# A change to a kernel

A Trainium2 kernel in Tile. Each change is traced through the code before it is run; then its result is given, and at the end why.

## The inputs

From the reference program:

~~~python
D_MODEL = 1024
BATCH = 1
SEQ = 1024
DEPTH = 1
MEM_LEN = 256
RMS_EPS = 1e-6
SB_HEADS = 16
SB_HEAD_DIM = 64
SB_WIDTH = SB_HEADS * SB_HEAD_DIM
SB_BLOCK = 128
SSM_EXPAND = 2
SSM_INNER = SSM_EXPAND * D_MODEL
SSM_HEAD_DIM = 64
SSM_HEADS = SSM_INNER // SSM_HEAD_DIM
SSM_GROUPS = 4
SSM_STATE = 128
SSM_CONV = 4
SSM_CHUNK = 128
SSM_CONV_DIM = SSM_INNER + 2 * SSM_GROUPS * SSM_STATE
XA_HEADS = 4
XA_HEAD_DIM = D_MODEL // XA_HEADS
FFN_HIDDEN = ((8 * D_MODEL + 767) // 768) * 256
IN_SIZES = (SB_WIDTH, SB_WIDTH, SB_WIDTH, SSM_INNER, SSM_CONV_DIM, SSM_HEADS, D_MODEL, D_MODEL)
IN_WIDTH = 3 * SB_WIDTH + SSM_INNER + SSM_CONV_DIM + SSM_HEADS + 2 * D_MODEL
kernel_name = "hybrid_stickbreak_ssd_gated_block"
_drawn_inputs = setup_inputs
def setup_inputs(seed: int = 0) -> dict:
    key = jax.random.key(seed)
    ks = jax.random.split(key, 32)
    f32 = jnp.float32
    def dense(k, shape, fan_in):
        return jax.random.normal(k, shape, f32) * (fan_in ** -0.5)
    def gain(k, shape):
        return 1.0 + 0.02 * jax.random.normal(k, shape, f32)
    dt0 = jnp.exp(jax.random.uniform(ks[5], (DEPTH, SSM_HEADS), f32,
                                     minval=math.log(1e-3), maxval=math.log(1e-1)))
    dt_bias = dt0 + jnp.log(-jnp.expm1(-dt0))
    a_log = jnp.log(jax.random.uniform(ks[6], (DEPTH, SSM_HEADS), f32, minval=1.0, maxval=16.0))
    return {
        "x": jax.random.normal(ks[0], (BATCH, SEQ, D_MODEL), f32),
        "mem": jax.random.normal(ks[1], (BATCH, MEM_LEN, D_MODEL), f32),
        "g_pre_mix": gain(ks[2], (DEPTH, D_MODEL)),
        "w_in": dense(ks[3], (DEPTH, D_MODEL, IN_WIDTH), D_MODEL),
        "conv_w": dense(ks[4], (DEPTH, SSM_CONV, SSM_CONV_DIM), SSM_CONV),
        "conv_b": 0.01 * jax.random.normal(ks[7], (DEPTH, SSM_CONV_DIM), f32),
        "dt_bias": dt_bias,
        "a_log": a_log,
        "d_skip": 1.0 + 0.1 * jax.random.normal(ks[8], (DEPTH, SSM_HEADS), f32),
        "g_ssm_norm": gain(ks[9], (DEPTH, SSM_INNER)),
        "w_br_att": dense(ks[10], (DEPTH, SB_WIDTH, D_MODEL), SB_WIDTH),
        "w_br_ssm": dense(ks[11], (DEPTH, SSM_INNER, D_MODEL), SSM_INNER),
        "w_mix_out": dense(ks[12], (DEPTH, D_MODEL, D_MODEL), D_MODEL),
        "g_post_mix": gain(ks[13], (DEPTH, D_MODEL)),
        "g_pre_xa": gain(ks[14], (DEPTH, D_MODEL)),
        "g_mem": gain(ks[15], (DEPTH, D_MODEL)),
        "w_xq": dense(ks[16], (DEPTH, D_MODEL, D_MODEL), D_MODEL),
        "w_xkv": dense(ks[17], (DEPTH, D_MODEL, 2 * D_MODEL), D_MODEL),
        "w_xo": dense(ks[18], (DEPTH, D_MODEL, D_MODEL), D_MODEL),
        "g_post_xa": gain(ks[19], (DEPTH, D_MODEL)),
        "g_pre_ffn": gain(ks[20], (DEPTH, D_MODEL)),
        "w_gu": dense(ks[21], (DEPTH, D_MODEL, 2 * FFN_HIDDEN), D_MODEL),
        "w_down": dense(ks[22], (DEPTH, FFN_HIDDEN, D_MODEL), FFN_HIDDEN),
        "g_post_ffn": gain(ks[23], (DEPTH, D_MODEL)),
    }
def setup_inputs(seed=0):
    import zlib
    import numpy as np
    out = dict(_drawn_inputs(seed))
    spreads = {}
    factors = {'conv_b': 6.044,
     'g_ssm_norm': 4.316,
     'g_post_mix': 3.446,
     'g_pre_xa': 4.465,
     'g_mem': 3.002,
     'g_post_xa': 12.957,
     'g_pre_ffn': 11.753,
     'g_post_ffn': 23.603}
    for name, (base, spread) in spreads.items():
        noise = np.random.default_rng([zlib.crc32(name.encode()), seed]).standard_normal(out[name].shape)
        drawn = base * np.exp(spread * noise) if base else spread * noise
        out[name] = __import__('jax').numpy.asarray(drawn.astype(out[name].dtype))
    for name, factor in factors.items():
        out[name] = (out[name] * factor).astype(out[name].dtype)
    return out
~~~

## The kernel

This version passes the check below. Parts that the changes do not touch are left out, as marked.

~~~python
from contextlib import ExitStack
import concourse.bass as bass
import concourse.tile as tile
from concourse import mybir
from concourse.masks import make_identity
from concourse._compat import with_exitstack
F32 = mybir.dt.float32
F32R = mybir.dt.float32r
BF16 = mybir.dt.bfloat16
AF = mybir.ActivationFunctionType
ALU = mybir.AluOpType
PSUM = bass.MemoryType.PSUM
DRAM = bass.MemoryType.DRAM
P = 128
S = 1024
D = 1024
KT = D // P
NCH = S // P
HALF = 512
EPS = 1e-6
C_Q, C_K, C_V, C_Z = 0, 1024, 2048, 3072
C_X, C_DT, C_GA = 5120, 8192, 8224
NH, HD = 16, 64
NG, GH = 4, 8
FFN = 2816
NF = FFN // P
ML = 256
@with_exitstack
def hybrid_block(ctx, tc, a, out, dbg=None):
    nc = tc.nc
    V, A, G, T = nc.vector, nc.scalar, nc.gpsimd, nc.tensor
    def pool(stack, name, bufs=1, space=None, side=None):
        kw = {} if space is None else {"space": space}
        if side is not None:
            kw["side"] = side
        if space is not DRAM:
            kw["reuse_waits"] = "tile"
        return stack.enter_context(tc.tile_pool(name=name, bufs=bufs, **kw))
    uid = [0]
    def mk(pl, shape, dt, tag, bufs=None):
        uid[0] += 1
        kw = {} if bufs is None else {"bufs": bufs}
        return pl.tile(shape, dt, tag=tag, name=f"{tag}_{uid[0]}", **kw)
    dram = pool(ctx, "scratch", 1, DRAM)
    def scr(name, shape, dt=F32):
        return dram.tile(shape, dt, tag=name, name=name)
    x_in, w_in = a["x"][0], a["w_in"][0]
    xs_d = [scr(f"xs_d{g}", [S, HALF]) for g in range(NG)]
    zs_d = scr("zs_d", [S, 2048])
# ... lines 50 to 52 left out
    v_d = [scr(f"v_d{i}", [S, 8 * P]) for i in range(2)]
    g_d = scr("g_d", [2 * D, S])
    o_d = scr("o_d", [D, S])
    acs_d = scr("acs_d", [32, S])
# ... lines 57 to 63 left out
    turn = [0]
    def hi_sb(o, i, eng=None):
        if eng is None:
            turn[0] += 1
            eng = "pa"[turn[0] % 2]
        if eng == "p":
            G.tensor_scalar(o, i, 1.0, 0.0, ALU.mult, ALU.add)
        elif eng == "v":
            V.tensor_copy(o, i)
        else:
            A.activation(o, i, AF.Copy)
    def lo_of(o, i, hi, eng=V):
        eng.tensor_tensor(o, i, hi.bitcast(F32), ALU.subtract)
    def mm3(ps, sh, sl, mh, ml, start, stop):
        T.matmul(ps, sh, mh, start=start, stop=False)
        T.matmul(ps, sh, ml, start=False, stop=False)
        T.matmul(ps, sl, mh, start=False, stop=stop)
    def load_split(wp, src, shape, rb=3, eng=None):
        raw = mk(wp, shape, F32, "wraw", bufs=rb)
        nc.sync.dma_start(raw, src)
        hi = mk(wp, shape, F32R, "whi")
        lo = mk(wp, shape, F32R, "wlo")
        hi_sb(hi, raw, eng)
        lo_of(lo, raw, hi)
        return hi, lo
    def colblock(w, c0, n=P):
        return w[:, c0:c0 + n].rearrange("(k p) f -> p k f", p=P)
    cp = pool(ctx, "const")
# ... lines 92 to 101 left out
    r0 = 0
    for nm, n in (("conv_b", 24),):
        nc.sync.dma_start(prm2[r0:r0 + n, :], a[nm][0].rearrange("(f p) -> f p", p=P))
        rows[nm] = r0
        r0 += n
    prmT = mk(cp, [P, 256], F32, "prmT")
    with tc.tile_pool(name="ps_prm", bufs=2, space=PSUM) as pp:
        for i, t in enumerate((prm1, prm2)):
            ps = mk(pp, [P, P], F32, "pprm")
            T.transpose(ps, t, ident)
            V.tensor_copy(prmT[:, i * P:(i + 1) * P], ps)
    pst0.close()
    def pcol(nm, k):
        c = P + rows[nm] + k
        return prmT[:, c:c + 1]
    def cw(t, f):
        return prmT[:, t * 24 + f:t * 24 + f + 1]
# ... lines 119 to 122 left out
    stats = pool(ctx, "stats", 16)
    def rstd_of(ms):
        r = mk(stats, [P, 1], F32, "rstd")
        G.tensor_scalar(r, ms, EPS, None, ALU.add)
        G.tensor_tensor(r, r, mhalf, ALU.pow)
        return r
    def pre_norm(psp, xt, yt, gbc, outs):
        ms = mk(stats, [P, 1], F32, "ms")
        A.activation(yt, xt, AF.Square, scale=D ** -0.5, accum_out=ms)
        V.scalar_tensor_tensor(yt, xt, rstd_of(ms), gbc, ALU.mult, ALU.mult)
        for kh, (hi, lo) in enumerate(outs):
            pt = mk(psp, [P, 4, P], F32, "tr")
            for k in range(4):
                T.transpose(pt[:, k, :], yt[:, (kh * 4 + k) * P:(kh * 4 + k + 1) * P], ident)
            A.activation(hi, pt, AF.Copy)
            V.tensor_tensor(lo, pt, hi.bitcast(F32), ALU.subtract)
    def load_gain(pl, nm):
        t = mk(pl, [P, D], F32, nm)
        nc.sync.dma_start(t, a[nm][0].partition_broadcast(P))
        return t
    def winograd_weights(rawp, sfp, swp, loads):
        r0 = mk(rawp, [P, 4, 2, P], F32, "wr")
        r1 = mk(rawp, [P, 4, 2, P], F32, "wr")
# ... lines 146 to 148 left out
        a11, a21, a12, a22 = r0[:, :, 0], r0[:, :, 1], r1[:, :, 0], r1[:, :, 1]
        s1, s2, s3, s4 = [mk(sfp, [P, 4, P], F32, "sf") for _ in range(4)]
        G.tensor_tensor(s1, a21, a22, ALU.add)
        G.tensor_tensor(s2, s1, a11, ALU.subtract)
        G.tensor_tensor(s3, a11, a21, ALU.subtract)
        G.tensor_tensor(s4, a12, s2, ALU.subtract)
        ws = []
        for t in (a11, s1, s2, a12, s3, s4, a22):
            w = mk(swp, [P, 4, P], F32R, "swh"), mk(swp, [P, 4, P], F32R, "swl")
            hi_sb(w[0], t, "a")
            lo_of(w[1], t, w[0])
            ws.append(w)
        return ws
    def acc3(ps, w, b, first, last):
        for k in range(4):
            T.matmul(ps, w[0][:, k, :], b[0][:, k, :], start=first and k == 0, stop=False, skip_group_check=True)
            T.matmul(ps, w[0][:, k, :], b[1][:, k, :], start=False, stop=False, skip_group_check=True)
            T.matmul(ps, w[1][:, k, :], b[0][:, k, :], start=False, stop=last and k == 3, skip_group_check=True)
    def winograd_pair(psp, ws, hb, y):
        wa11, ws1, ws2, wa12, ws3, ws4, wa22 = ws
        pa_, pc_ = mk(psp, [P, HALF], F32, "mm"), mk(psp, [P, HALF], F32, "mm")
        acc3(pa_, wa11, hb["b11"], True, False)
        A.activation(y[0][0], pa_, AF.Copy)
        acc3(pc_, ws1, hb["t1"], True, False)
        A.activation(y[1][1], pc_, AF.Copy)
        acc3(pa_, ws2, hb["t2"], False, False)
        A.activation(y[0][1], pa_, AF.Copy)
        pb_ = mk(psp, [P, HALF], F32, "mm")
        acc3(pb_, wa12, hb["b21"], True, True)
        V.tensor_tensor(y[0][0], y[0][0], pb_, ALU.add)
        acc3(pa_, ws3, hb["t3"], False, False)
        V.tensor_tensor(y[1][1], y[1][1], pa_, ALU.add)
        acc3(pc_, ws4, hb["b22"], False, True)
        V.tensor_tensor(y[0][1], y[0][1], pc_, ALU.add)
        acc3(pa_, wa22, hb["t4"], False, True)
        return pa_
    HB = ("b11", "b21", "b22", "t1")
    HT = ("t2", "t3", "t4")
    with ExitStack() as pa:
        hp_ = pool(pa, "hT")
        hb = {n: tuple(mk(hp_, [P, 4, HALF], F32R, n + s) for s in "hl") for n in HB}
        pa2 = ExitStack()
        hp2_ = pool(pa2, "hT2")
        hb.update({n: tuple(mk(hp2_, [P, 4, HALF], F32R, n + s) for s in "hl") for n in HT})
        with ExitStack() as p1:
            t4 = pool(p1, "t4x0", 4)
            tt = pool(p1, "tcomb", 4)
            bt = pool(p1, "b12t", 2)
            mp = pool(p1, "memp")
            mt4 = pool(p1, "t4mem", 2)
            wp = pool(p1, "w1", 2, side="right")
            psp = pool(p1, "ps1", 2, PSUM)
            gm = load_gain(mp, "g_mem")
            mh = mk(mp, [P, KT, ML], F32R, "mh")
            mlo = mk(mp, [P, KT, ML], F32R, "ml")
            def normed(src, gbc):
                xt = mk(t4, [P, D], F32, "x4")
                nc.sync.dma_start(xt, src)
                yt = mk(t4, [P, D], F32, "x4")
                ms = mk(stats, [P, 1], F32, "ms")
                A.activation(yt, xt, AF.Square, scale=D ** -0.5, accum_out=ms)
                V.scalar_tensor_tensor(yt, xt, rstd_of(ms), gbc, ALU.mult, ALU.mult)
                return yt
            def turned(yt, kh):
                pt = mk(psp, [P, 4, P], F32, "tr", bufs=4)
                for k in range(4):
                    T.transpose(pt[:, k, :], yt[:, (kh * 4 + k) * P:(kh * 4 + k + 1) * P], ident)
                return pt
            for m in range(2):
                yt = normed(a["mem"][0][m * P:(m + 1) * P, :], gm)
                for kh in range(2):
                    pt = turned(yt, kh)
                    ks, cs = slice(kh * 4, kh * 4 + 4), slice(m * P, (m + 1) * P)
                    A.activation(mh[:, ks, cs], pt, AF.Copy)
                    V.tensor_tensor(mlo[:, ks, cs], pt, mh[:, ks, cs].bitcast(F32), ALU.subtract)
            gx = load_gain(mp, "g_pre_mix")
            def chunk_pair(c):
                cs = slice(c * P, (c + 1) * P)
                ya, yb = [normed(x_in[i * P:(i + 1) * P, :], gx) for i in (c, c + 4)]
                x11, x21, x12, x22 = turned(ya, 0), turned(ya, 1), turned(yb, 0), turned(yb, 1)
                def put(nm, t):
                    hi, lo = (x[:, :, cs] for x in hb[nm])
                    A.activation(hi, t, AF.Copy)
                    V.tensor_tensor(lo, t, hi.bitcast(F32), ALU.subtract)
                put("b11", x11)
                bh = mk(bt, [P, 4, P], F32R, "b12")
                bl = mk(bt, [P, 4, P], F32R, "b12")
                A.activation(bh, x12, AF.Copy)
                V.tensor_tensor(bl, x12, bh.bitcast(F32), ALU.subtract)
                nc.sync.dma_start(hb_d[0][:, :, cs], bh.bitcast(F32))
                nc.sync.dma_start(hb_d[1][:, :, cs], bl.bitcast(F32))
                t1, t2, t3, t4_ = [mk(tt, [P, 4, P], F32, "tc") for _ in range(4)]
                A.activation(t1, x12, AF.Copy)
                V.tensor_tensor(t3, x22, t1, ALU.subtract)
                V.tensor_tensor(t1, t1, x11, ALU.subtract)
                put("b22", x22)
                V.tensor_tensor(t2, x22, t1, ALU.subtract)
                put("b21", x21)
                V.tensor_tensor(t4_, x21, t2, ALU.subtract)
                for nm, t in (("t1", t1), ("t3", t3), ("t2", t2), ("t4", t4_)):
                    put(nm, t)
            for f in range(KT):
                whi, wlo = load_split(wp, colblock(a["w_xkv"][0], f * P), [P, KT, P], 3)
                pk = mk(psp, [P, HALF], F32, "mm", bufs=4)
                for k in range(KT):
                    mm3(pk[:, :ML], whi[:, k, :], wlo[:, k, :], mh[:, k, :], mlo[:, k, :], k == 0, k == KT - 1)
                ko = mk(mt4, [P, HALF], F32, "ko")
                A.activation(ko[:, :ML], pk[:, :ML], AF.Copy)
                nc.sync.dma_start(kT_d[:, f, :], ko[:, :ML])
                if f % 2 == 1:
                    chunk_pair(f // 2)
            for n in range(2):
                pv = [mk(psp, [P, HALF], F32, "mm", bufs=4) for m in range(2)]
                for kk in range(4):
                    src = a["w_xkv"][0][kk * 256:(kk + 1) * 256, D + n * HALF:D + (n + 1) * HALF].rearrange("(k p) f -> p k f", p=P)
                    whi, wlo = [t.rearrange("p (k2 r) f -> p k2 (r f)", k2=2) for t in load_split(wp, src, [P, 2, HALF], 3)]
                    for m in range(2):
                        for k in range(2 * kk, 2 * kk + 2):
                            mm3(pv[m], mh[:, k, m * P:(m + 1) * P], mlo[:, k, m * P:(m + 1) * P], whi[:, k % 2, :], wlo[:, k % 2, :], k == 0, k == KT - 1)
                for m in range(2):
                    vo = mk(mt4, [P, HALF], F32, "ko")
                    A.activation(vo, pv[m], AF.Copy)
                    nc.sync.dma_start(vx_d[m * P:(m + 1) * P, n * HALF:(n + 1) * HALF], vo)
        with ExitStack() as p1:
# ... lines 273 to 275 left out
            op = pool(p1, "zo", 2)
            psp = pool(p1, "psz", 4, PSUM)
            def block(r0, c0):
                ts = []
                for j in range(2):
                    t = mk(rp, [P, 2, HALF], F32, "zr")
                    nc.sync.dma_start(t, w_in[r0 + j * 256:r0 + (j + 1) * 256, c0:c0 + HALF].rearrange("(k p) f -> p k f", p=P))
                    ts.append(t)
                return ts
            def put_z(c, i, x):
                sg = mk(op, [P, S], F32, "zo")[:, 0:HALF]
                A.activation(sg, x, AF.Sigmoid)
                V.tensor_tensor(sg, x, sg, ALU.mult)
                nc.sync.dma_start(zs_d[c * P:(c + 1) * P, i * HALF:(i + 1) * HALF], sg)
            def put_v(c, i, x):
                vt = mk(op, [P, 8, P], F32R, "zo")
                xv = x.rearrange("p (h d) -> p h d", d=HD)
                A.activation(vt[:, :, 0:HD], xv, AF.Copy)
                V.tensor_tensor(vt[:, :, HD:P], xv, vt[:, :, 0:HD].bitcast(F32), ALU.subtract)
                nc.sync.dma_start(v_d[i][c * P:(c + 1) * P, :], vt.rearrange("p h d -> p (h d)").bitcast(F32))
            def token_major(j, c0, put, i0):
                a11 = block(0, c0)
                a21 = block(0, c0 + HALF)
# ... lines 299 to 301 left out
                def both(fn):
                    for q in range(2):
                        fn(q)
                def product(ps, ts, nm, first, last):
                    for q in range(2):
                        for r in range(2):
# ... lines 308 to 318 left out
                def bank(x):
                    return [mk(psp, [P, HALF], F32, banks[x]) for _ in range(4)]
# ... lines 321 to 372 left out
        with ExitStack() as p1:
# ... lines 374 to 380 left out
            def adjacent(c0):
                def loads(r, kh):
                    yield r.rearrange("p k b f -> p k (b f)"), w_in[kh * 512:(kh + 1) * 512, c0:c0 + 2 * P].rearrange("(k p) f -> p k f", p=P)
                return loads
            pend = []
            def tail(f, acc):
                dst = xs_d[f // 4][:, (f % 4) * P:(f % 4 + 1) * P] if f < 16 else bt_d[f - 16]
                for half in range(2):
                    pt = mk(ps1, [P, HALF], F32, "tr")
                    for c in range(4):
                        cc = half * 4 + c
                        T.transpose(pt[:, c * P:(c + 1) * P], acc[:, cc * P:(cc + 1) * P], ident)
                    st = mk(t2, [P, HALF], F32, "b2")
                    A.activation(st, pt, AF.Copy)
                    nc.sync.dma_start(dst[half * HALF:(half + 1) * HALF].rearrange("(c p) f -> p c f", p=P),
                                      st.rearrange("p (c f) -> p c f", f=P))
            def conv(f, y):
                acc = mk(t4, [P, S], F32, "b4")
                A.activation(acc, y, AF.Identity, scale=cw(3, f), bias=pcol("conv_b", f))
                for sh in (1, 2, 3):
                    V.scalar_tensor_tensor(acc[:, sh:], y[:, :S - sh], cw(3 - sh, f), acc[:, sh:], ALU.mult, ALU.add)
                A.activation(y, acc, AF.Sigmoid)
                G.tensor_tensor(acc, acc, y, ALU.mult)
                if 16 <= f < 20:
# ... lines 405 to 407 left out
                else:
                    pend.append((f, acc))
            def gate(f, y):
                A.activation(y, y, AF.Sigmoid)
                nc.sync.dma_start(g_d[f * P:(f + 1) * P, :], y)
            def pair(c0, f, fin):
                ws = winograd_weights(rp, sfp, swp, adjacent(c0))
                y = [mk(t4, [P, S], F32, "b4") for _ in range(2)]
                ys = [[t[:, 0:HALF], t[:, HALF:S]] for t in y]
                p = winograd_pair(psp, ws, hb, ys)
                while pend:
                    tail(*pend.pop(0))
                A.activation(ys[1][0], p, AF.Copy)
                fin(f, y[0])
                fin(f + 1, y[1])
            jobs = [(C_X + f * P, f, conv) for f in list(range(16, 24, 2)) + list(range(0, 16, 2))]
            gts = [(C_GA + f * P, f, gate) for f in range(0, 16, 2)]
            order = []
            for i in range(4):
                order += [jobs[3 * i], gts[2 * i], jobs[3 * i + 1], gts[2 * i + 1], jobs[3 * i + 2]]
            for j in order[::-1]:
                pair(*j)
            while pend:
                tail(*pend.pop(0))
            b12 = tuple(mk(hp_, [P, 4, HALF], F32R, "t1" + s) for s in "hl")
            for i in range(2):
                nc.sync.dma_start(b12[i].bitcast(F32), hb_d[i])
            quarters = [[hb["b11"], b12], [hb["b21"], hb["b22"]]]
            def hT(k, half):
                return tuple(t[:, k % 4, :] for t in quarters[k // 4][half])
            wd = mk(t2, [P, HALF], F32, "b2")[:, 0:256].rearrange("p (k f) -> p k f", k=KT)
            nc.sync.dma_start(wd, colblock(w_in, C_DT, 32))
            wdh, wdl = [mk(swp, [P, 4, P], F32R, n)[:, 0:2].rearrange("p a (k f) -> p (a k) f", f=32) for n in ("swh", "swl")]
            hi_sb(wdh, wd, "a")
            lo_of(wdl, wd, wdh)
            dtb = mk(cp, [32, 1], F32, "dtb")
            nc.sync.dma_start(dtb, a["dt_bias"][0].unsqueeze(1))
            aneg = mk(cp, [P, 1], F32, "aneg")
            for q in range(4):
                nc.sync.dma_start(aneg[q * 32:(q + 1) * 32], a["a_log"][0].unsqueeze(1))
            A.activation(aneg, aneg, AF.Exp)
            QT = S // 4
            da, db = [mk(t4, [P, S], F32, "b4") for _ in range(2)]
            u, e, rc, q_ = [da[:, i * QT:(i + 1) * QT] for i in range(4)]
            keep = db[:, 0:QT]
            for half in range(2):
                ps = mk(psp, [P, HALF], F32, "mm")
                for k in range(KT):
                    mm3(ps[0:32], wdh[:, k, :], wdl[:, k, :], *hT(k, half), k == 0, k == KT - 1)
                for j in range(2):
                    q = half * 2 + j
                    V.tensor_scalar(u[q * 32:(q + 1) * 32], ps[0:32, j * QT:(j + 1) * QT], dtb, None, ALU.add)
            V.scalar_tensor_tensor(e, u, -1.0, u, ALU.mult, ALU.max)
            A.activation(e, e, AF.Exp, scale=-1.0)
            V.tensor_scalar(rc, e, 2.0, None, ALU.add)
            V.reciprocal(rc, rc)
# ... lines 464 to 488 left out
            V.tensor_scalar(nacm, acm, -1.0, None, ALU.mult)
            V.tensor_tensor(wm, cdm, acm, ALU.subtract)
            A.activation(wm, wm, AF.Exp)
            V.tensor_tensor(wm, wm, dtm, ALU.mult)
            A.activation(cdm, cdm, AF.Exp)
        pa2.close()
        with ExitStack() as p2:
            vp = pool(p2, "vp", 2, side="right")
            nbp = pool(p2, "nb", 2, side="right")
            t2 = pool(p2, "t2b", 2, side="right")
            cb_ = pool(p2, "cst2", 1, side="right")
            bp = pool(p2, "beta", 4, side="right")
            wt = pool(p2, "wt", 4, side="right")
            qk = pool(p2, "qk", 4, side="right")
            wp = pool(p2, "w2", 2, side="right")
            psm = pool(p2, "psm", 3, PSUM)
            psc = pool(p2, "psc", 2, PSUM)
            pst = pool(p2, "pst", 2, PSUM)
            psv = pool(p2, "psv", 1, PSUM)
            mask = mk(cb_, [P, S], BF16, "mask")
            V.memset(mask, 0.0)
            G.affine_select(mask[:, S - P:], mask[:, S - P:], [[-1, P]], ALU.is_gt, 1.0, base=0, channel_multiplier=1)
            def dense(c0, evac):
                st = {}
                def first():
                    st["w"] = load_split(wp, colblock(w_in, c0), [P, KT, P], 1)
                def part(half, kk):
                    def run():
                        if kk == 0:
                            st["ps"] = mk(psm, [P, HALF], F32, "mm")
                        whi, wlo = st["w"]
                        for k in range(kk * 4, kk * 4 + 4):
                            mm3(st["ps"], whi[:, k, :], wlo[:, k, :], *hT(k, half), k == 0, k == KT - 1)
                        if kk == 1:
                            evac(st["ps"], half)
                    return run
                return [first, part(0, 0), part(0, 1), part(1, 0), part(1, 1)]
            heads = {}
            def qk_proj(hp):
                for j in range(2):
                    heads[2 * hp + j] = {}
                def ev_q(ps, half):
                    sl = slice(half * HALF, (half + 1) * HALF)
                    for j in range(2):
                        hd = heads[2 * hp + j]
                        if half == 0:
                            hd["q"] = mk(qk, [P, S], F32R, "qs")
                        pj = ps[j * HD:(j + 1) * HD]
                        q = hd["q"]
                        A.activation(q[0:HD, sl], pj, AF.Copy)
                        V.tensor_tensor(q[HD:P, sl], pj, q[0:HD, sl].bitcast(F32), ALU.subtract)
                def ev_k(ps, half):
                    sl = slice(half * HALF, (half + 1) * HALF)
                    for j in range(2):
                        hd = heads[2 * hp + j]
                        if half == 0:
                            hd["kh"] = mk(qk, [P, S], F32R, "kh")
                            hd["kl"] = mk(qk, [P, S], F32R, "kl")
                        pj = ps[j * HD:(j + 1) * HD]
                        kh, kl = hd["kh"], hd["kl"]
                        A.activation(kh[0:HD, sl], pj, AF.Copy)
                        V.tensor_tensor(kl[0:HD, sl], pj, kh[0:HD, sl].bitcast(F32), ALU.subtract)
                        nc.sync.dma_start(kh[HD:P, sl].bitcast(F32), kh[0:HD, sl].bitcast(F32))
                        nc.sync.dma_start(kl[HD:P, sl].bitcast(F32), kl[0:HD, sl].bitcast(F32))
                return dense(C_Q + hp * P, ev_q), dense(C_K + hp * P, ev_k)
            def scores(h, half, tb, betas):
                def run():
                    hd = heads[h]
                    b = half * 4 + tb
                    L = (b + 1) * P
                    beta = mk(bp, [P, (half + 1) * HALF], F32, f"beta{half}")
                    nb = mk(nbp, [P, S], F32, "nb")
                    betas.append(beta)
                    for s0 in range(0, L, HALF):
                        s1 = min(L, s0 + HALF)
                        ps = mk(psc, [P, HALF], F32, "sc")[:, :s1 - s0]
                        T.matmul(ps, hd["q"][:, b * P:(b + 1) * P], hd["kh"][:, s0:s1], start=True, stop=False)
                        T.matmul(ps, hd["q"][:, b * P:(b + 1) * P], hd["kl"][:, s0:s1], start=False, stop=True)
                        A.activation(nb[:, s0:s1], ps, AF.Sigmoid, scale=-(HD ** -0.5))
                        A.activation(beta[:, s0:s1], ps, AF.Sigmoid, scale=HD ** -0.5)
                    V.tensor_tensor_scan(nb[:, 0:L][:, ::-1], nb[:, 0:L][:, ::-1], mask[:, S - L:][:, ::-1], 1.0, ALU.mult, ALU.max)
                    G.tensor_tensor(beta[:, :L - 1], beta[:, :L - 1], nb[:, 1:L], ALU.mult)
                    G.affine_select(beta[:, L - P:L], beta[:, L - P:L], [[-1, P]], ALU.is_gt, 0.0, base=0, channel_multiplier=1)
                return run
            ots = {}
            def values(h, half, betas):
                st = {}
                ni = 4 * (half + 1)
                def tr(i):
                    if i == 0:
                        if half == 0:
                            vt = mk(vp, [P, NCH, P], F32R, "v")
                            nc.sync.dma_start(vt.bitcast(F32), v_d[h // 8][:, (h % 8) * P:(h % 8 + 1) * P].rearrange("(c p) d -> p c d", p=P))
                            heads[h]["v"] = vt
                    t0 = max(0, i - 4 * half)
                    pt = mk(pst, [P, HALF], F32, "tr")
                    for tb in range(t0, 4):
                        T.transpose(pt[:, tb * P:(tb + 1) * P], betas[tb][:, i * P:(i + 1) * P], ident)
                    wh = mk(wt, [P, HALF], F32R, "wth")
                    wl = mk(wt, [P, HALF], F32R, "wtl")
                    A.activation(wh[:, t0 * P:], pt[:, t0 * P:], AF.Copy)
                    V.tensor_tensor(wl[:, t0 * P:], pt[:, t0 * P:], wh[:, t0 * P:].bitcast(F32), ALU.subtract)
                    st[i] = (wh, wl, t0 * P)
                def av(i):
                    if i == 0:
                        st["po"] = mk(psv, [P, HALF], F32, "av")
                    po, vt = st["po"], heads[h]["v"]
                    wh, wl, off = st[i]
                    T.matmul(po[:, off:], vt[:, i, :], wh[:, off:], start=i == 0, stop=False)
                    T.matmul(po[:, off:], vt[:, i, :], wl[:, off:], start=False, stop=i == ni - 1)
                    if i == ni - 1:
                        hp, j = h // 2, h % 2
                        if (hp, half) not in ots:
                            ots[hp, half] = mk(t2, [P, HALF], F32, "oT")
                        o = ots[hp, half]
                        tmp = mk(t2, [P, HALF], F32, "gt")[0:HD]
                        A.activation(tmp, po[HD:P], AF.Copy)
                        V.tensor_tensor(o[j * HD:(j + 1) * HD], po[0:HD], tmp, ALU.add)
                        if j == 1:
                            nc.sync.dma_start(o_d[hp * P:(hp + 1) * P, half * HALF:(half + 1) * HALF], o)
                def step(i):
                    def run():
                        if i < ni:
                            tr(i)
                        if i > 1:
                            av(i - 2)
                    return run
                return [step(i) for i in range(ni + 2)]
            def interleave(*lists):
                items = []
                for n, (l, a0, a1) in enumerate(lists):
                    for i, f in enumerate(l):
                        items.append((a0 + (a1 - a0) * (i + 0.5) / len(l), n, f))
                for _, _, f in sorted(items, key=lambda t: t[:2]):
                    f()
            def qk_quanta(hp):
                if hp >= NH // 2:
                    return [[]] * 4
                q, k = qk_proj(hp)
                return [q[:3], q[3:] + k[:1], k[1:3], k[3:]]
            for q in qk_quanta(0):
                for f in q:
                    f()
            NM = 2 * NH
            betas = {m: [] for m in range(NM)}
            nxt = qk_quanta(1)
            interleave(([scores(0, 0, tb, betas[0]) for tb in range(4)], 0, 0.7), (nxt[0], 0, 1))
            for m in range(NM):
                h, half = m // 2, m % 2
                hp, r = m // 4, m % 4
                s1 = [scores((m + 1) // 2, (m + 1) % 2, tb, betas[m + 1]) for tb in range(4)] if m + 1 < NM else []
                if r == 3:
                    nxt = qk_quanta(hp + 2)
                interleave((values(h, half, betas[m]), 0, 1), (s1, 0, 0.7), (nxt[(r + 1) % 4], 0, 1))
    accp = pool(ctx, "a8", 4)
    acc_ = [mk(accp, [P, 2, S], F32, "a8") for _ in range(4)]
    acc = [acc_[f // 2][:, f % 2, :] for f in range(KT)]
    with ExitStack() as p3:
        gb = pool(p3, "gbs", 2)
        sm = pool(p3, "smp", 2)
        t4 = pool(p3, "s4p", 4)
        t2 = pool(p3, "s2p", 16)
        wp = pool(p3, "w3", 3)
        ot = pool(p3, "ots", 2)
        ps = pool(p3, "ps3", 1, PSUM)
        def bc(t, c, g, n=HD):
            return t[:, c, g * GH:(g + 1) * GH].unsqueeze(2).to_broadcast([P, GH, n])
        def v3(t, n=HD):
            return t.rearrange("p (h d) -> p h d", d=n)
        grp = {}
        chk = {}
        def open_group(g):
            d = grp[g] = {}
            d["gng"] = mk(gb, [P, HALF], F32, "gng")
            nc.sync.dma_start(d["gng"], a["g_ssm_norm"][0][g * HALF:(g + 1) * HALF].partition_broadcast(P))
        def prep(n):
# ... lines 665 to 668 left out
            rows_ = slice(c * P, (c + 1) * P)
            seg = d["seg"] = mk(t4, [P, GH, P], F32, "s4")
            nc.sync.dma_start(seg, acs_d[g * GH:(g + 1) * GH, rows_].partition_broadcast(P))
            bfm = mk(sm, [P, P], F32, "bfm")
            nc.sync.dma_start(bfm, bf_d[g][:, rows_])
            cfm = d["cfm"] = mk(sm, [P, P], F32, "cfm", bufs=5)
            nc.sync.dma_start(cfm, cf_d[g][:, rows_])
            xs = d["xs"] = mk(t2, [P, HALF], F32, "s2")
            nc.sync.dma_start(xs, xs_d[g][rows_, :])
            pm = mk(ps, [P, P], F32, "pm")
# ... lines 679 to 781 left out
        NN = NG * NCH
# ... lines 783 to 802 left out
    def big_weight(wb, w):
        wh, wl = [], []
        for k in range(KT):
            raw = mk(wb, [P, D], F32, "wraw", bufs=2)
            nc.sync.dma_start(raw, w[k * P:(k + 1) * P, :])
            wh.append(mk(wb, [P, D], F32R, "bh"))
            wl.append(mk(wb, [P, D], F32R, "bl"))
            hi_sb(wh[k], raw)
            lo_of(wl[k], raw, wh[k])
        return wh, wl
    x1 = ExitStack()
    wbig = pool(x1, "wbigA", 8)
    with ExitStack() as p4:
        wp = pool(p4, "w4", 2)
        op = pool(p4, "oatt")
        t2 = pool(p4, "t2m", 6)
        ps = pool(p4, "ps4", 4, PSUM)
# ... lines 820 to 843 left out
        wmix = big_weight(wbig, a["w_mix_out"][0])
    def out_proj(half, act, w, t4, psp, x_src, x_dst, gpost, gpre, nxt):
        wh, wl = w
        for ci in range(4):
# ... lines 848 to 868 left out
    t4 = pool(xt4, "t4x", 3, side="right")
    psx = ExitStack()
    psp = pool(psx, "psx", 2, PSUM)
    def quad(pl, tag):
        return [tuple(mk(pl, [P, 4, HALF], F32R, tag) for _ in range(2)) for _ in range(2)]
    def wq_load(rawp, tag, src, rb=None):
        raw = mk(rawp, [P, KT, P], F32, tag, rb)
        nc.sync.dma_start(raw, src)
        hi = mk(wq, [P, KT, P], F32R, "qhi")
        lo = mk(wq, [P, KT, P], F32R, "qlo")
        hi_sb(hi, raw)
        lo_of(lo, raw, hi)
        return hi, lo
    def proj(w, act):
        pq = mk(psp, [P, HALF], F32, "mm")
        for k in range(KT):
            hi, lo = act[k // 4]
            mm3(pq, w[0][:, k, :], w[1][:, k, :], hi[:, k % 4, :], lo[:, k % 4, :], k == 0, k == KT - 1)
        return pq
# ... lines 888 to 891 left out
        for half in range(2):
# ... lines 893 to 984 left out
    NSTD = 2
    with ExitStack() as q4:
        rp = pool(q4, "rawf", 3)
        t2 = pool(q4, "t2f", 6)
        tx = pool(q4, "tx", 2)
        wst = pool(q4, "wst", 2)
        psp = pool(q4, "psf", 8, PSUM)
        def gated(f, half, gate, up):
            sg = mk(t2, [P, HALF], F32, "t2")
            A.activation(sg, gate, AF.Sigmoid)
            V.tensor_tensor(sg, sg, gate, ALU.mult)
            V.tensor_tensor(sg, sg, up, ALU.mult)
            nc.sync.dma_start(gu_d[f * P:(f + 1) * P, half * HALF:(half + 1) * HALF], sg)
        def standard(f):
            ws = [wq_load(rp, "wraw", colblock(w_gu, c0 + f * P)) for c0 in (0, FFN)]
            for half in range(2):
                gate, up = [proj(w, hf[half]) for w in ws]
                gated(f, half, gate, up)
        b11, b21 = hf[0]
        b12, b22 = hf[1]
        t1, t2_, t3 = [tuple(mk(pl, [P, 4, HALF], F32R, tag) for _ in range(2))
                       for pl, tag in ((h2, "h2"), (h2, "h2"), (tx, "tx"))]
        def whole(pair, k, eng):
            t = mk(t2, [P, HALF], F32, "t2")
            eng.tensor_tensor(t, pair[0][:, k, :].bitcast(F32), pair[1][:, k, :].bitcast(F32), ALU.add)
            return t
        def split(t, pair, k):
            hi_sb(pair[0][:, k, :], t, "a")
            lo_of(pair[1][:, k, :], t, pair[0][:, k, :])
        def combos(k):
            x11, x12, x22 = whole(b11, k, G), whole(b12, k, V), whole(b22, k, G)
            V.tensor_tensor(x11, x12, x11, ALU.subtract)
            split(x11, t1, k)
            G.tensor_tensor(x12, x22, x12, ALU.subtract)
            split(x12, t3, k)
            V.tensor_tensor(x22, x22, x11, ALU.subtract)
            split(x22, t2_, k)
# ... lines 1022 to 1031 left out
        def strassen(f):
# ... lines 1033 to 1053 left out
            ss = [tuple(x[:, i] for x in s4) for i in range(4)]
            def product(ps, w, b, first, last):
                for k in range(4):
                    T.matmul(ps, w[0][:, k, :], b[0][:, k, :], start=first and k == 0, stop=False, skip_group_check=True)
                    T.matmul(ps, w[0][:, k, :], b[1][:, k, :], start=False, stop=False, skip_group_check=True)
                    T.matmul(ps, w[1][:, k, :], b[0][:, k, :], start=False, stop=last and k == 3, skip_group_check=True)
            def keep(ps):
                t = mk(t2, [P, HALF], F32, "t2")
                A.activation(t, ps, AF.Copy)
                return t
# ... lines 1064 to 1086 left out
        t4 = pool(q5, "t4f", 3)
# ... lines 1088 to 1093 left out
        for gi, fs in enumerate(groups):
# ... lines 1095 to 1128 left out
        for nm, t in loc.items():
            if nm in dbg:
                nc.sync.dma_start(dbg[nm], t)
_INS = ["x", "mem", "g_pre_mix", "w_in", "conv_w", "conv_b", "dt_bias", "a_log", "d_skip", "g_ssm_norm",
        "w_br_att", "w_br_ssm", "w_mix_out", "g_post_mix", "g_pre_xa", "g_mem", "w_xq", "w_xkv", "w_xo",
        "g_post_xa", "g_pre_ffn", "w_gu", "w_down", "g_post_ffn"]
def kernel(**inputs):
# ... lines 1136 to 1142 left out
    for name in _INS:
        v = _np.ascontiguousarray(inputs[name])
        arrays[f"in_{name}_dram"] = v
        args[name] = nc.dram_tensor(f"in_{name}_dram", v.shape, _mybir.dt.from_np(v.dtype), kind="ExternalInput").ap()
    out = nc.dram_tensor("out_0_dram", (1, S, D), F32, kind="ExternalOutput").ap()
# ... lines 1148 to 1152 left out
~~~

## The check

Each version is built for the chip and then run in the instruction-level simulator with its race detector on. The run must end, and the outputs must be finite and agree with the reference within bounds. A version can fail by a data race, a semaphore race, a deadlock, NaN or inf, wrong values, a read of memory that it has not written, or a refusal by the build. The simulator fills memory that was never written with NaN and refuses most reads of bytes that still belong to an earlier tile. Tile gives a tile its slot at its first write; tiles of one tag take their slots in the order in which the code first writes them, while other ready work may be reordered; a deadlock over slots is found when the kernel is built.

## Change 1, to the kernel above

~~~diff
--- before.py
+++ after.py
@@ -75,9 +75,10 @@
     def lo_of(o, i, hi, eng=V):
         eng.tensor_tensor(o, i, hi.bitcast(F32), ALU.subtract)
     def mm3(ps, sh, sl, mh, ml, start, stop):
-        T.matmul(ps, sh, mh, start=start, stop=False)
+        first = T.matmul(ps, sh, mh, start=start, stop=False)
         T.matmul(ps, sh, ml, start=False, stop=False)
         T.matmul(ps, sl, mh, start=False, stop=stop)
+        return first
     def load_split(wp, src, shape, rb=3, eng=None):
         raw = mk(wp, shape, F32, "wraw", bufs=rb)
         nc.sync.dma_start(raw, src)
@@ -159,6 +160,9 @@
             lo_of(w[1], t, w[0])
             ws.append(w)
         return ws
+    def issue_behind(ins, mark):
+        tc.add_manual_dep(ins.ins, mark.ins.name,
+                          mybir.DependencyInfo(mybir.DependencyClass.NoSync, mybir.DependencyReason.DATA), reason="order")
     def acc3(ps, w, b, first, last):
         for k in range(4):
             T.matmul(ps, w[0][:, k, :], b[0][:, k, :], start=first and k == 0, stop=False, skip_group_check=True)
@@ -184,6 +188,7 @@
         return pa_
     HB = ("b11", "b21", "b22", "t1")
     HT = ("t2", "t3", "t4")
+    LATE_GATES = 4
     with ExitStack() as pa:
         hp_ = pool(pa, "hT")
         hb = {n: tuple(mk(hp_, [P, 4, HALF], F32R, n + s) for s in "hl") for n in HB}
@@ -204,11 +209,11 @@
             def normed(src, gbc):
                 xt = mk(t4, [P, D], F32, "x4")
                 nc.sync.dma_start(xt, src)
-                yt = mk(t4, [P, D], F32, "x4")
+                junk = mk(mt4, [P, D], BF16, "junk")
                 ms = mk(stats, [P, 1], F32, "ms")
-                A.activation(yt, xt, AF.Square, scale=D ** -0.5, accum_out=ms)
-                V.scalar_tensor_tensor(yt, xt, rstd_of(ms), gbc, ALU.mult, ALU.mult)
-                return yt
+                A.activation(junk, xt, AF.Square, scale=D ** -0.5, accum_out=ms)
+                V.scalar_tensor_tensor(xt, xt, rstd_of(ms), gbc, ALU.mult, ALU.mult)
+                return xt
             def turned(yt, kh):
                 pt = mk(psp, [P, 4, P], F32, "tr", bufs=4)
                 for k in range(4):
@@ -226,10 +231,10 @@
                 cs = slice(c * P, (c + 1) * P)
                 ya, yb = [normed(x_in[i * P:(i + 1) * P, :], gx) for i in (c, c + 4)]
                 x11, x21, x12, x22 = turned(ya, 0), turned(ya, 1), turned(yb, 0), turned(yb, 1)
-                def put(nm, t):
+                def put(nm, t, eng=V):
                     hi, lo = (x[:, :, cs] for x in hb[nm])
                     A.activation(hi, t, AF.Copy)
-                    V.tensor_tensor(lo, t, hi.bitcast(F32), ALU.subtract)
+                    eng.tensor_tensor(lo, t, hi.bitcast(F32), ALU.subtract)
                 put("b11", x11)
                 bh = mk(bt, [P, 4, P], F32R, "b12")
                 bl = mk(bt, [P, 4, P], F32R, "b12")
@@ -246,7 +251,7 @@
                 put("b21", x21)
                 V.tensor_tensor(t4_, x21, t2, ALU.subtract)
                 for nm, t in (("t1", t1), ("t3", t3), ("t2", t2), ("t4", t4_)):
-                    put(nm, t)
+                    put(nm, t, G)
             for f in range(KT):
                 whi, wlo = load_split(wp, colblock(a["w_xkv"][0], f * P), [P, KT, P], 3)
                 pk = mk(psp, [P, HALF], F32, "mm", bufs=4)
@@ -421,11 +426,17 @@
                 fin(f, y[0])
                 fin(f + 1, y[1])
             jobs = [(C_X + f * P, f, conv) for f in list(range(16, 24, 2)) + list(range(0, 16, 2))]
-            gts = [(C_GA + f * P, f, gate) for f in range(0, 16, 2)]
-            order = []
-            for i in range(4):
-                order += [jobs[3 * i], gts[2 * i], jobs[3 * i + 1], gts[2 * i + 1], jobs[3 * i + 2]]
-            for j in order[::-1]:
+            gts = [(C_GA + f * P, f, gate) for f in range(0, 16 - LATE_GATES, 2)]
+            order = [(-(-(i + 0.5) / len(l)), n, j) for n, l in enumerate((jobs, gts)) for i, j in enumerate(l)]
+            order = [t[2] for t in sorted(order, key=lambda t: t[:2])]
+            order.remove(gts[-1])
+            order.append(gts[-1])
+            wd = mk(t2, [P, HALF], F32, "b2")[:, 0:256].rearrange("p (k f) -> p k f", k=KT)
+            nc.sync.dma_start(wd, colblock(w_in, C_DT, 32))
+            wdh, wdl = [mk(t2, [P, KT, 32], F32R, n, bufs=1) for n in ("wdh", "wdl")]
+            hi_sb(wdh, wd, "a")
+            lo_of(wdl, wd, wdh)
+            for j in order:
                 pair(*j)
             while pend:
                 tail(*pend.pop(0))
@@ -435,11 +446,6 @@
             quarters = [[hb["b11"], b12], [hb["b21"], hb["b22"]]]
             def hT(k, half):
                 return tuple(t[:, k % 4, :] for t in quarters[k // 4][half])
-            wd = mk(t2, [P, HALF], F32, "b2")[:, 0:256].rearrange("p (k f) -> p k f", k=KT)
-            nc.sync.dma_start(wd, colblock(w_in, C_DT, 32))
-            wdh, wdl = [mk(swp, [P, 4, P], F32R, n)[:, 0:2].rearrange("p a (k f) -> p (a k) f", f=32) for n in ("swh", "swl")]
-            hi_sb(wdh, wd, "a")
-            lo_of(wdl, wd, wdh)
             dtb = mk(cp, [32, 1], F32, "dtb")
             nc.sync.dma_start(dtb, a["dt_bias"][0].unsqueeze(1))
             aneg = mk(cp, [P, 1], F32, "aneg")
@@ -501,13 +507,16 @@
             wt = pool(p2, "wt", 4, side="right")
             qk = pool(p2, "qk", 4, side="right")
             wp = pool(p2, "w2", 2, side="right")
-            psm = pool(p2, "psm", 3, PSUM)
-            psc = pool(p2, "psc", 2, PSUM)
+            psm = pool(p2, "psm", 2, PSUM)
+            psc = pool(p2, "psc", 3, PSUM)
             pst = pool(p2, "pst", 2, PSUM)
             psv = pool(p2, "psv", 1, PSUM)
             mask = mk(cb_, [P, S], BF16, "mask")
             V.memset(mask, 0.0)
             G.affine_select(mask[:, S - P:], mask[:, S - P:], [[-1, P]], ALU.is_gt, 1.0, base=0, channel_multiplier=1)
+            marks = []
+            PIN = 8
+            FQ = 1
             def dense(c0, evac):
                 st = {}
                 def first():
@@ -517,12 +526,14 @@
                         if kk == 0:
                             st["ps"] = mk(psm, [P, HALF], F32, "mm")
                         whi, wlo = st["w"]
-                        for k in range(kk * 4, kk * 4 + 4):
-                            mm3(st["ps"], whi[:, k, :], wlo[:, k, :], *hT(k, half), k == 0, k == KT - 1)
-                        if kk == 1:
+                        for k in range(kk * FQ, kk * FQ + FQ):
+                            ins = mm3(st["ps"], whi[:, k, :], wlo[:, k, :], *hT(k, half), k == 0, k == KT - 1)
+                            if k == kk * FQ and len(marks) >= PIN:
+                                issue_behind(ins, marks[-PIN])
+                        if kk == KT // FQ - 1:
                             evac(st["ps"], half)
                     return run
-                return [first, part(0, 0), part(0, 1), part(1, 0), part(1, 1)]
+                return [first] + [part(half, kk) for half in range(2) for kk in range(KT // FQ)]
             heads = {}
             def qk_proj(hp):
                 for j in range(2):
@@ -551,6 +562,12 @@
                         nc.sync.dma_start(kh[HD:P, sl].bitcast(F32), kh[0:HD, sl].bitcast(F32))
                         nc.sync.dma_start(kl[HD:P, sl].bitcast(F32), kl[0:HD, sl].bitcast(F32))
                 return dense(C_Q + hp * P, ev_q), dense(C_K + hp * P, ev_k)
+            def gate_proj(gi):
+                def ev(ps, half):
+                    gt = mk(t2, [P, HALF], F32, "gt")
+                    A.activation(gt, ps, AF.Sigmoid)
+                    nc.sync.dma_start(g_d[gi * P:(gi + 1) * P, half * HALF:(half + 1) * HALF], gt)
+                return dense(C_GA + gi * P, ev)
             def scores(h, half, tb, betas):
                 def run():
                     hd = heads[h]
@@ -563,7 +580,7 @@
                         s1 = min(L, s0 + HALF)
                         ps = mk(psc, [P, HALF], F32, "sc")[:, :s1 - s0]
                         T.matmul(ps, hd["q"][:, b * P:(b + 1) * P], hd["kh"][:, s0:s1], start=True, stop=False)
-                        T.matmul(ps, hd["q"][:, b * P:(b + 1) * P], hd["kl"][:, s0:s1], start=False, stop=True)
+                        marks.append(T.matmul(ps, hd["q"][:, b * P:(b + 1) * P], hd["kl"][:, s0:s1], start=False, stop=True))
                         A.activation(nb[:, s0:s1], ps, AF.Sigmoid, scale=-(HD ** -0.5))
                         A.activation(beta[:, s0:s1], ps, AF.Sigmoid, scale=HD ** -0.5)
                     V.tensor_tensor_scan(nb[:, 0:L][:, ::-1], nb[:, 0:L][:, ::-1], mask[:, S - L:][:, ::-1], 1.0, ALU.mult, ALU.max)
@@ -571,6 +588,7 @@
                     G.affine_select(beta[:, L - P:L], beta[:, L - P:L], [[-1, P]], ALU.is_gt, 0.0, base=0, channel_multiplier=1)
                 return run
             ots = {}
+            LAG = 3
             def values(h, half, betas):
                 st = {}
                 ni = 4 * (half + 1)
@@ -595,7 +613,7 @@
                     po, vt = st["po"], heads[h]["v"]
                     wh, wl, off = st[i]
                     T.matmul(po[:, off:], vt[:, i, :], wh[:, off:], start=i == 0, stop=False)
-                    T.matmul(po[:, off:], vt[:, i, :], wl[:, off:], start=False, stop=i == ni - 1)
+                    marks.append(T.matmul(po[:, off:], vt[:, i, :], wl[:, off:], start=False, stop=i == ni - 1))
                     if i == ni - 1:
                         hp, j = h // 2, h % 2
                         if (hp, half) not in ots:
@@ -610,10 +628,10 @@
                     def run():
                         if i < ni:
                             tr(i)
-                        if i > 1:
-                            av(i - 2)
+                        if i >= LAG:
+                            av(i - LAG)
                     return run
-                return [step(i) for i in range(ni + 2)]
+                return [step(i) for i in range(ni + LAG)]
             def interleave(*lists):
                 items = []
                 for n, (l, a0, a1) in enumerate(lists):
@@ -625,7 +643,8 @@
                 if hp >= NH // 2:
                     return [[]] * 4
                 q, k = qk_proj(hp)
-                return [q[:3], q[3:] + k[:1], k[1:3], k[3:]]
+                n = KT // FQ + 1
+                return [q[:n], q[n:] + k[:1], k[1:n], k[n:]]
             for q in qk_quanta(0):
                 for f in q:
                     f()
@@ -633,13 +652,18 @@
             betas = {m: [] for m in range(NM)}
             nxt = qk_quanta(1)
             interleave(([scores(0, 0, tb, betas[0]) for tb in range(4)], 0, 0.7), (nxt[0], 0, 1))
+            late = [f for gi in range(16 - LATE_GATES, 16) for f in gate_proj(gi)]
             for m in range(NM):
                 h, half = m // 2, m % 2
                 hp, r = m // 4, m % 4
                 s1 = [scores((m + 1) // 2, (m + 1) % 2, tb, betas[m + 1]) for tb in range(4)] if m + 1 < NM else []
                 if r == 3:
                     nxt = qk_quanta(hp + 2)
-                interleave((values(h, half, betas[m]), 0, 1), (s1, 0, 0.7), (nxt[(r + 1) % 4], 0, 1))
+                dn = nxt[(r + 1) % 4]
+                if m >= NM - 5:
+                    n = -(-len(late) // (NM - m))
+                    dn, late = late[:n], late[n:]
+                interleave((values(h, half, betas[m]), 0, 1), (s1, 0, 0.7), (dn, 0, 1))
     accp = pool(ctx, "a8", 4)
     acc_ = [mk(accp, [P, 2, S], F32, "a8") for _ in range(4)]
     acc = [acc_[f // 2][:, f % 2, :] for f in range(KT)]
~~~

### Trace

1. Hunks, in order.
   - `mm3` returns its first matmul.
   - `issue_behind` adds a NoSync edge between two TensorE instructions.
   - `LATE_GATES = 4`.
   - `normed` squares into a BF16 `junk` tile (pool `mt4`, 2 slots) and normalises `xt` in place.
   - `put` takes an engine, and the four combinations use `G`.
   - Pair order is rebuilt: `gts` shrinks to 6 entries, and `wd`, `wdh`, `wdl` move ahead of the pairs, the last two into new tags of `t2`.
   - The old `wd` block is removed.
   - `psm` goes 3→2 and `psc` 2→3. `marks`, `PIN`, `FQ` are new.
   - `dense` has one k per part.
   - `gate_proj` uses tag `gt`.
   - `scores` and `av` append marks.
   - `LAG = 3` replaces the lag of 2.
   - `qk_quanta` slices use `n`.
   - `late` replaces `dn` for the last five m.

2. `normed`. `A.activation(junk, xt, AF.Square, ..., accum_out=ms)` reads `xt` and writes BF16 to SBUF. The accumulator `ms` stays F32, so the sum is not low precision; the Trainium skill page on ScalarE activation tables says the fp32 results are what gets added. Nothing reads `junk`. Then `V.scalar_tensor_tensor(xt, xt, rstd_of(ms), gbc, ...)` writes `xt` elementwise over itself, after the square has read it (a WAR that Tile orders). `x4` now holds one tile per call: two live in `chunk_pair`, against 4 slots.

3. Does `junk` fit? KiB per partition in that phase:
   - hT 64, hT2 48, x4 16, tc 8, b12 4
   - memp: 4+8+8+4 = 24
   - mt4: ko 4 + junk 4 = 8
   - w1: wraw 12 + whi 8 + wlo 8 = 28

   The sum is 200 KiB, or 204800 bytes, plus const and stats. Usable space is about 212992 bytes, leaving 8192. Visible const and stats are prmT 1024, ident probably 512, the one-column `dtb` and `aneg`, and 32 small stat slots. The rest is created in omitted lines. The passing attention phase sums to 64+8+8+8+2+24+16+48+20 = 198 KiB on top of the same outer pools, so these are known only to be at most about 10 KiB. The total cannot be formed; a residual space risk stays open.

4. `put(nm, t, G)`. The sources `t1`, `t3`, `t2`, `t4_` are SBUF `tc` tiles, `hi` and `lo` are SBUF slices of `hb`. GpSimd touches no PSUM here. The calls for `b11`, `b22`, `b21` read PSUM tiles and keep the default `V`. `G.tensor_scalar` already writes F32R tiles in `hi_sb`. The `lo` write is a cross-engine read of `hi` from ScalarE, which Tile orders by access.

5. Pair order. The key is `-(-(i + 0.5) / len(l))`, which is +(i+0.5)/len. There are 12 jobs and 6 gates: jobs at 0.042, 0.125, 0.208..., gates at 0.083, 0.25.... The sort sees only `t[:2]`. `order.remove(gts[-1])` compares tuples by value and removes (C_GA+10·128, 10, gate), which is appended last. All 18 entries run once.
   Could the ascending order leave too many `b4` slots live? `pend` carries at most the two accumulators of one job, and the next pair adds two `y` tiles before `tail` frees them. The old order also had adjacent jobs (`jobs[2]` beside `jobs[3]`), so the peak is no higher. Part of `conv` is left out. The final `while pend` still follows the loop.

6. Early `wd`. Its DMA reads external `w_in` and fills [P,8,32]. `hi_sb(wdh, wd, "a")` and `lo_of` write all 8×32 elements of `wdh` and `wdl` before `mm3(ps[0:32], wdh[:, k, :], ...)` reads them. They have private one-slot tags in `t2`, so no `swh` rotation or tail store can take them. `wd` itself is free after the two conversions, so its `b2` slot returns. Growth is 2 KiB.

7. PSUM in attention: psm 2 + psc 3 + pst 2 + psv 1 = 8 banks, all [P,512] F32. A dense group opens one `mm` tile, closes at k=7 and is evacuated at `kk == KT // FQ - 1` = 7. Only one is open in code order, so two slots suffice.

8. `dense` with FQ=1. The list is `first` plus 16 parts. First part: k=0, start true. Middle: k=4, neither flag. Last: k=7, stop true, evac. In `qk_quanta`, n=9: `q[:9]` is the load plus half 0, `q[9:] + k[:1]` is half 1 plus the k load, `k[1:9]` and `k[9:]` are the k halves. Every part appears once, in order. Heads 2 and 3 finish at m=2, before `scores` for m+1=4 is traced at m=3. Weight liveness: q's pair is last read before k's first part, within two slots.

9. Do the manual edges create a cycle? `issue_behind(ins, marks[-PIN])` ties a projection matmul to a mark appended earlier, and only when `len(marks) >= 8`. The argument order is from the later instruction to the earlier one's name, the form described for such edges. Both are on TensorE, whose matmuls start and complete in program order, so NoSync needs no semaphore. The two write different PSUM tiles, so no data wait is replaced. Every edge points backwards in code order. A loop would therefore need a tag whose live tiles exceed its slots in code order; step 10 checks that.

10. `LAG = 3`. Step i runs `tr(i)` then `av(i-3)`.
   - half 0, ni=4: 7 steps. Step 3 writes tile 3 while 0, 1, 2 are live: four tiles, four `wth`/`wtl` slots. `av(0)` then frees tile 0, before `tr(4)` in a longer run.
   - half 1, ni=8: step 7 writes tile 7, live 4..7, then `av(4)`. Steps 8, 9, 10 run av(5), av(6), av(7).

   All avs 0..ni-1 run, and the next head starts with none live. `st["po"]` is made at av(0) and drained at the last, so the single `av` bank is never needed twice. The slots match exactly with no overrun.

11. Other slots. `pt` is freed within `tr`. Betas alternate between `beta0` and `beta1`, four slots each, and each set is consumed before its tag returns. `oT` keeps two halves in two slots. `gt` is shared by `tmp` and the gate store, both of shape [P,HALF] and both short-lived: one is consumed by the add, one by a DMA. Two slots suffice.

12. Late gates. `gts` covers blocks 0..11 and `gate_proj` 12..15, the same columns `C_GA + gi * P` and rows of `g_d`. `late` has 4·17 = 68 items. The slices are m=27: ceil(68/5)=14; m=28: 54/4→14; m=29: 40/3→14; m=30: 13; m=31: 13. The sum is 68. Is any projection overwritten by `dn`? `qk_quanta(7)` is created at m=23 and used at m=23..26. At m=27 `qk_quanta(8)` gives empty lists, so none is lost. Splitting a dense mid-half keeps `st["ps"]`. `hT` reads `b11`, `b12`, `b21`, `b22` in `hp_`, open until `pa` ends.

13. The readers of `g_d` come after `p2` and go through a tracked DRAM tile, so the later writes order before them. The gate arithmetic changes from the Winograd form to plain three-term matmuls, which is no less accurate.

14. Weighing. No race, overrun or missing write was found. The riskiest new access is the fourth live `wth`/`wtl` tile, closed by `wt = pool(p2, "wt", 4, ...)` with `av(i - LAG)` in the same step. The open item is phase 1 space with `junk`, partly in omitted lines; that would be a build refusal. The forecast is a pass.

Verdict before the run: it passes the check (chance of passing: 84 in 100).

### Result

The version passed the check.

## Why change 1 passed

A near version read memory that it had not written, or went out of bounds:

~~~text
RuntimeError: Attempt to read data for sbuf tensor kh_2131_10012 (id: 1583) accessed memory that's potentially conflicting with
  - kh_1819_8800 (line 43, id: 1383)
~~~

From that version to this one:

~~~diff
--- before.py
+++ after.py
@@ -661,5 +661,5 @@
                     nxt = qk_quanta(hp + 2)
                 dn = nxt[(r + 1) % 4]
-                if m >= NM - 6:
+                if m >= NM - 5:
                     n = -(-len(late) // (NM - m))
                     dn, late = late[:n], late[n:]
~~~

The place most easily broken is the hand-over in the last rounds, where `dn, late = late[:n], late[n:]` discards whatever `dn = nxt[(r + 1) % 4]` had picked. `qk_quanta(7)` is made at m=23, and its four lists run at m=23, 24, 25 and 26. The last one, `k[n:]`, is the second half of the key projection for heads 14 and 15. `if m >= NM - 5` starts at m=27, where `qk_quanta(8)` returns `[[]] * 4`, so only empty lists are discarded.

With `NM - 6` the replacement starts at m=26 and drops `k[n:]`. Columns 512 to 1023 of `kh` and `kl` for those heads are then never written. `scores` for head 14, half 1, traced at m=28, still reads `hd["kh"][:, s0:s1]` there. The message names exactly such a read: a `kh` tile whose bytes still conflict with an older `kh` tile. With four `kh` slots and two heads per pair, the older one is likely a head of pair 5. The rule comes from the code and the message: each projection quantum must be issued before its columns are read.

The four-slot `wth`/`wtl` rotation under `LAG = 3` also holds, because `av(i - LAG)` follows `tr(i)`.

On a chip. No chip run of this version is shown, and a pass in the simulator leaves that open.

The trace in hindsight. The forecast was right. Step 12 decided it: it asked whether `dn` overwrites a projection, placed `qk_quanta(7)` at m=23..26, and found empty lists at m=27. The near version breaks exactly there. The slices that step 12 gives for the passing version recount as 14, 14, 14, 13, 13 = 68.

Step 14 called the fourth `wth`/`wtl` tile the riskiest access, while the near run points to the hand-over.

The result settles step 3's space doubt: 204800 bytes plus the unseen outer pools fit the build. Steps 3 and 5 rested partly on left-out lines, and step 13's claim that the readers of `g_d` come after `p2` rested on lines not printed.

To carry over. When a software-pipelined loop replaces a scheduled work list with another from some iteration on, compute the last iteration at which the old list is non-empty and check that the switch comes strictly after it.
